# A change to a kernel

A Trainium2 kernel in raw Bass. Each change is traced through the code before it is run; then its result is given, and at the end why.

## The inputs

From the reference program:

~~~python
D_MODEL = 2048
BATCH = 1
SEQ = 512
DEPTH = 2
W_CONV = D_MODEL // 2
HEAD_DIM = 64
N_Q_HEADS = (D_MODEL // 2) // HEAD_DIM
N_KV_HEADS = N_Q_HEADS // 4
GQA_GROUP = N_Q_HEADS // N_KV_HEADS
W_ATT = N_Q_HEADS * HEAD_DIM
W_KV = N_KV_HEADS * HEAD_DIM
W_MIX = W_CONV + W_ATT
IN_SPLITS = [W_CONV, W_CONV, W_CONV, W_ATT, W_KV, W_KV, W_ATT]
W_IN = sum(IN_SPLITS)
CONV_WIDTH = 31
CONV_PAD = CONV_WIDTH // 2
WINDOW = 128
BLK = 128
NUM_BUCKETS = 32
MAX_DISTANCE = 128
PLE_DIM = 256
EPS = 1e-6
NEG = -1e30
DEPTH_2 = 1
N_MIXERS = 3
NORM_EPS = 1e-6
NEG_INF = -1e30
TINY = 1e-30
Q_BLOCK = 128
N_BUCKETS = 32
BUCKET_MAX_DIST = 2048
N_BIAS_HEADS = 16
LRU_WIDTH = D_MODEL
LRU_BLOCKS = 8
LRU_BLOCK_W = LRU_WIDTH // LRU_BLOCKS
CONV_W = 4
LRU_C = 8.0
DIL_PATTERNS = ((128, 1), (512, 4), (2048, 16))
N_DIL = len(DIL_PATTERNS)
DIL_HEADS = 16
DIL_HEAD_DIM = 64
DIL_WIDTH = DIL_HEADS * DIL_HEAD_DIM
DIL_IN_COLS = N_DIL * 3 * DIL_WIDTH + DIL_WIDTH
NSA_HEADS = 16
WIN = 512
def setup_inputs(seed=0):
    out = dict(first_inputs(seed))
    for name, value in second_inputs(seed + 1).items():
        if name != "x":
            out[name + "_2"] = value
    return out
def setup_inputs(seed=0):
    import zlib
    import numpy as np
    out = dict(_drawn_inputs(seed))
    spreads = {}
    factors = {'norm_g': 5.199,
     'conv_b': 3.633,
     'cln_g': 6.242,
     'cln_b': 6.936,
     'sink': 8.0,
     'pe_g': 15.867,
     'a_b_r_2': 40.429,
     'a_b_i_2': 8.0,
     'a_conv_b_2': 2.743}
    for name, (base, spread) in spreads.items():
        noise = np.random.default_rng([zlib.crc32(name.encode()), seed]).standard_normal(out[name].shape)
        drawn = base * np.exp(spread * noise) if base else spread * noise
        out[name] = jnp.asarray(drawn.astype(out[name].dtype))
    for name, factor in factors.items():
        out[name] = (out[name] * factor).astype(out[name].dtype)
    return out
~~~

## The kernel

This version passes the check below. Parts that the changes do not touch are left out, as marked.

~~~python
import concourse.bass as bass
from concourse import mybir
from contextlib import ExitStack, contextmanager
D = 2048
S = 512
P = 128
NT = D // P
DEPTH = 2
WC = D // 2
CT = WC // P
DH = 64
HQ, HKV, GQ = 16, 4, 4
TAPS = 31
MID = TAPS // 2
BLK = 128
NB = S // BLK
PK = 2
TAPS2 = 4
# ... lines 19 to 21 left out
UT = 8
UW = UT * P
RING = 4
A_U, KV_U, Z_U, OUT_U, PE_U, PG_U = 48, 8, 32, 32, 4, 32
# ... lines 26 to 30 left out
PG0 = PE0 + PE_U
LAYER_U = PG0 + PG_U
# ... lines 33 to 35 left out
XB0 = B0
# ... lines 37 to 41 left out
N_KV, N_Z, N_OUT, N_PG, LAYER_N = 24, 28, 44, 60, 76
NB0 = DEPTH * LAYER_N
# ... lines 44 to 47 left out
V_PEG, V_CB, V_LG, V_LB, V_SINK, V_CW = 0, 16, 24, 32, 40, 56
LV_W = V_CW + CT * TAPS
W_FG, W_PRE, W_POST, W_CB, W_BR, W_BI, W_LAM, W_CW = (16 * i for i in range(8))
W_NORM = W_CW + NT * TAPS2
# ... lines 52 to 54 left out
class Steps:
    def __init__(self, eng, sem):
        self.eng, self.sem, self.base, self.n = eng, sem, 0, 0
    def did(self, ins):
        ins.then_inc(self.sem, 1)
        self.n += 1
    def settle(self, back=0):
        self.eng.wait_ge(self.sem, self.base + (self.n - back))
    @contextmanager
    def loop(self, lo, hi, per):
        base, n = self.base, self.n
        with self.eng.Fori(lo, hi) as i:
            self.base, self.n = base + (i * per + (n - lo * per) if per else n), 0
            yield i
            assert self.n == per, (self.n, per)
        self.base, self.n = base, n + per * (hi - lo)
def pair_of(n):
    t, b = n // NB, n % NB
    lo, hi = max(0, b - 1), min(NB, b + 2)
    return t, b, t // GQ, lo, hi - lo
def build(nc, x, pin, lvec, vec2, relb, onehot, band, eye, w, out):
# ... lines 76 to 78 left out
    with ctx:
# ... lines 80 to 83 left out
        def tl(buf, t):
            return buf[:, bass.ds(t * S, S)]
        H = sb("H", NT * S)
# ... lines 87 to 93 left out
        WH = sb("WH", RING * UW, R32)
        WL = sb("WL", RING * UW, R32)
        Y = sb("Y", NT * S)
        a2 = sb("a2", 6 * S)
        T = sb("T", 6 * S)
        acc = sb("acc", S)
        rs = sb("rs", S)
        ident = sb("ident", P)
        ones = sb("ones", P)
        lv = sb("lv", LV_W)
        v2 = sb("v2", V2_W)
# ... lines 105 to 107 left out
        praw = a2[:, 0:PK * S]
        XCH0, XCL0, XCH1, XCL1 = (nc.alloc_sbuf_tensor_at(n, [P, 2 * S], R32, offset=nc.lookup_mloc(H).addr + (XC + 2 * i) * S * 4)
                                  for i, n in enumerate(("XCH0", "XCL0", "XCH1", "XCL1")))
        XCH, XCL = (XCH0, XCH1), (XCL0, XCL1)
        PH, PL = (nc.alloc_sbuf_tensor_at(n, [P, PK * S], R32, offset=nc.lookup_mloc(a2).addr + (1 + i) * PK * S * 4)
                  for i, n in enumerate(("PH", "PL")))
        banks = [ctx.enter_context(nc.psum_tensor(n, [P, S], F))
                 for n in ("acc0", "acc1", "att", "stat", "sc0", "sc1", "tr0", "tr1")]
# ... lines 116 to 121 stand in the diff
        line_dram = nc.dram_tensor("bias_line", [HQ, S], F)
        bias_dram = nc.dram_tensor("bias_band", [HQ, P, 3 * BLK], F).ap()
        raw_in = [sem(f"raw_in{s}") for s in range(RING)]
        wh_ready = sem("wh_ready")
        wl_ready = sem("wl_ready")
        w_used = sem("w_used")
        h_in = [sem(f"h_in{c}") for c in range(4)]
        h_out = [sem(f"h_out{c}") for c in range(4)]
# ... lines 130 to 137 left out
        tile_out = sem("tile_out")
        h_ready = sem("h_ready")
        hsq_ready = sem("hsq_ready")
        hsum_ready = sem("hsum_ready")
# ... lines 142 to 144 left out
        stat_done = sem("stat_done")
        root_ready = sem("root_ready")
        ones_ready = sem("ones_ready")
        fsq_ready = sem("fsq_ready")
        fsum_ready = sem("fsum_ready")
# ... lines 150 to 176 left out
        e_out = sem("e_out")
        esq_ready = sem("esq_ready")
        esum_ready = sem("esum_ready")
        g_th = sem("g_th")
# ... lines 181 to 201 left out
        def _(sp):
            def load(v, s):
                sp.dma_start(raw[:, s * UW:(s + 1) * UW],
                             w[bass.ds(v, 1)].rearrange("a p n -> (a p) n")).then_inc(raw_in[s], 16)
            def units(first, lo, hi, order=(0, 1, 2, 3)):
                with sp.Fori(0, (hi - lo) // RING) as i:
                    for s in range(RING):
                        sp.wait_ge(wl_ready, first + (i * RING + (lo + s + 1)))
# ... lines 210 to 212 left out
            def h_dma(c, store):
                part = slice(c * 4 * S, (c + 1) * 4 * S)
                if store:
                    sp.dma_start(h_spill[:, part], H[:, part]).then_inc(h_out[c], 16)
                else:
                    sp.dma_start(H[:, part], h_spill[:, part]).then_inc(h_in[c], 16)
# ... lines 219 to 222 left out
            def load_x(c):
                sp.dma_start(H[:, c * 4 * S:(c + 1) * 4 * S], x[:, c * 4 * S:(c + 1) * 4 * S]).then_inc(h_in[c], 16)
            load(0, 0)
            sp.dma_start(v2[:, :], vec2).then_inc(vec2_in, 16)
# ... lines 227 to 247 left out
            sp.dma_start(bias_dram, bass.AP(line_dram, P - 1, [[S, HQ], [-1, P], [1, 3 * BLK]])).then_inc(line_out, 16)
            for ly in range(DEPTH):
                u0 = ly * LAYER_U
                sp.wait_ge(hsum_ready, ly * NT + NT)
                sp.dma_start(lv[:, :], lvec[bass.ds(ly, 1)].rearrange("a p n -> (a p) n")).then_inc(lv_in, 16)
# ... lines 253 to 262 left out
                for c in range(4):
                    sp.wait_ge(h_out[c], ly * 16 + 16)
# ... lines 265 to 277 left out
            for c in range(4):
                sp.wait_ge(h_out[c], DEPTH * 16 + 16)
                h_dma(c, False)
            sp.dma_start(praw, pin[DEPTH]).then_inc(p_in, 16)
            units(B0, WO0 - B0, UNITS - B0 - RING)
            for lo, hi in ((0, 4), (4, 8), (8, 12), (12, 14), (14, 16)):
                sp.wait_ge(o_ready, hi)
                sp.dma_start(out[:, lo * S:hi * S], H[:, lo * S:hi * S]).then_inc(out_sent, 16)
            sp.wait_ge(out_sent, 5 * 16)
        @block.gpsimd
        def _(pool):
            def lows(lo, hi):
                with pool.Fori(lo // RING, hi // RING) as i:
                    for s in range(RING):
                        pool.wait_ge(wh_ready, i * RING + (s + 1))
# ... lines 293 to 297 left out
            for t in range(1, NT, 2):
                pool.tensor_tensor(tl(Y, t), tl(Y, t), rs[:, :], ALU.mult).then_inc(o_scaled, 1)
            lows(WP0 + RING, UNITS)
        @block.scalar
        def _(act):
# ... lines 303 to 305 left out
            def prep(first, v):
                act.wait_ge(raw_in[v % RING], first * (16 // RING) + 16 * (v // RING + 2))
                act.wait_ge(w_used, first + (v + 1))
                high(v % RING)
            def prep_loop(first, lo, n, i, per):
                act.wait_ge(raw_in[n % RING], first * (16 // RING) + (i * (16 * per // RING) + 16 * ((lo + n) // RING + 2)))
                act.wait_ge(w_used, first + (i * per + (lo + n + 1)))
                high(n % RING)
# ... lines 314 to 317 left out
            def xhigh(t, src, scale=1.0):
                act.activation(tl(XH, t), src, ACT.Copy, scale=scale).then_inc(xh_ready, 1)
            def root(dst, count, mean):
                act.wait_ge(stat_done, count)
                act.activation(dst, N[:, :], ACT.Sqrt, bias=eps[:, 0:1], scale=mean).then_inc(root_ready, 1)
            def norm_col(n, t):
                return v2[:, bass.ds(n * NT + (W_NORM + t), 1)]
# ... lines 325 to 332 left out
            for t in range(NT):
# ... lines 334 to 336 left out
                if t >= 3:
                    act.wait_ge(hsum_ready, t - 2)
                act.activation(tl(T, 3 + t % 3), tl(H, t), ACT.Square).then_inc(hsq_ready, 1)
            act.wait_ge(norm_ready, 1)
            for ly in range(DEPTH):
                u0 = ly * LAYER_U
                n0 = ly * LAYER_N
                root(rs[:, :], ly * 4 + 1, 1.0 / D)
                with act.Fori(0, CT // 2) as i:
                    for h in range(2):
                        for k in range(6):
                            prep_loop(u0, A0, 6 * h + k, i, 12)
                            if k == 2:
                                act.wait_ge(tile_out, n0 + (i * 6 + (3 * h + 1 + 2)))
                                act.activation(tl(T, h), tl(T, h), ACT.Tanh).then_inc(glu_th, 1)
# ... lines 352 to 355 left out
                for t in range(CT):
# ... lines 357 to 359 left out
                    act.activation(tl(T, t % 2), tl(Y, t), ACT.Square).then_inc(ysq_ready, 1)
# ... lines 361 to 365 left out
                for j in range(2):
                    act.wait_ge(vtr_done, ly * 2 + (j + 1))
                    act.activation(H[:, VT * S:(VT + 2) * S].rearrange("p (t c) -> p t c", t=NB)[:, :, j * P:(j + 1) * P],
                                   TR[j][:, :].rearrange("p (t c) -> p t c", t=NB), ACT.Copy).then_inc(v_ready, 1)
# ... lines 370 to 386 left out
                for n, u in enumerate(UNIT_AT):
                    if u is not None:
                        if u == Z_U - 1:
                            act.wait_ge(w_used, u0 + OUT0)
# ... lines 391 to 394 left out
                        if u % 2 == 1:
                            j = u // 2
                            act.wait_ge(tile_out, n0 + (N_Z + j + 1 + 2))
                            act.activation(tl(T, 2 + j % 2), tl(T, j % 2), ACT.Tanh).then_inc(z_th, 1)
# ... lines 399 to 402 left out
                    if u is not None and u % 2 == 0 and u // 2 < CT:
                        act.wait_ge(ln_ready, ly * CT + (u // 2 + 1))
                        act.activation(tl(T, 5), tl(Y, u // 2), ACT.Tanh).then_inc(ln_th, 1)
                prep(u0, OUT0 - 1)
                for t in range(2, NT):
                    act.wait_ge(y_ready, ly * NT + (t + 1))
                    xhigh(t, tl(Y, t))
# ... lines 410 to 412 left out
                preps(u0, OUT0 + 16, PE0)
                for t in range(NT):
                    if t % 4 == 3:
                        prep(u0, PE0 + t // 4)
                    else:
                        act.wait_ge(e_done, ly * 12 + (t // 4 * 3 + t % 4 + 1))
                    act.activation(tl(Y, t), FOUR[t % 4][:, :], ACT.Copy, scale=0.5).then_inc(e_out, 1)
# ... lines 420 to 463 stand in the diff
            act.wait_ge(fvar_ready, 1)
            act.activation(rs[:, :], tl(T, 4), ACT.Sqrt, bias=eps[:, 0:1], scale=1.0 / D).then_inc(root_ready, 1)
            prep(B0, 2)
            prep(B0, 3)
            preps(B0, 4, 16)
            act.wait_ge(lam_ready, 1)
            act.activation(T[:, 4 * S:4 * S + NT], T[:, 4 * S:4 * S + NT], ACT.Exp, scale=-1.0).then_inc(lam_exp, 1)
            preps(B0, 16, RG0 - B0)
            la, ti, dk = (lambda m: tl(a2, m)), (lambda m: tl(a2, 2 + m)), (lambda m: tl(a2, 4 + m))
            for c in range(4):
                act.wait_ge(h_out[c], DEPTH * 16 + 16)
            def xc_high(g):
                for m in range(2):
                    act.wait_ge(xc_ready, 2 * g + m + 1)
                    act.activation(tl(XCH[g % 2], m), tl(Y, 2 * g + m), ACT.Copy).then_inc(xch_ready, 1)
            xc_high(0)
            for g in range(GROUPS):
                k = RG0 - B0 + GROUP_U * g
                def gate_tanh(m):
                    act.wait_ge(tile_out, NB0 + 16 + 2 * g + m + 1 + 2)
                    act.activation(tl(T, 2 + m), tl(T, m), ACT.Tanh).then_inc(gt_th, 1)
                prep(B0, k)
                if g + 1 < GROUPS:
                    xc_high(g + 1)
                act.wait_ge(w_used, B0 + k + 2)
# ... lines 489 to 499 left out
                for m in range(2):
                    act.activation(la(m), la(m), ACT.Tanh, scale=-1.0).then_inc(lru_exp, 1)
                act.wait_ge(lru_exp, 6 * g + 2)
                for m in range(2):
                    act.activation(ti(m), dk(m), ACT.Square).then_inc(lru_exp, 1)
# ... lines 505 to 512 left out
            act.wait_ge(w_used, WO0)
# ... lines 514 to 516 left out
            def osquares(lo, hi):
                with act.Fori(lo, hi) as i:
                    for j in range(2):
                        prep_loop(B0, WO0 - B0, 2 * j, i, 4)
                        prep_loop(B0, WO0 - B0, 2 * j + 1, i, 4)
                        act.wait_ge(tile_out, i * 2 + (NB0 + 32 + j + 1))
                        act.activation(tl(T, j), G[j][:, :], ACT.Square).then_inc(osq_ready, 1)
            osquares(0, 4)
            act.wait_ge(p_in, DEPTH * 16 + 16)
# ... lines 526 to 528 left out
            for t in range(NT):
                if t % 4 == 3:
                    prep(B0, WP0 - B0 + t // 4)
                else:
                    act.wait_ge(e_done, DEPTH * 12 + (t // 4 * 3 + t % 4 + 1))
                if t >= 4:
                    act.wait_ge(h2_ready, t - 3)
                act.activation(tl(T, 2 + t) if t < 4 else tl(Y, t - 4), FOUR[t % 4][:, :], ACT.Copy,
                               scale=0.5).then_inc(e_out, 1)
# ... lines 538 to 542 left out
            def wgate(first, j, i=0):
                act.wait_ge(tile_out, i * 2 + (NB0 + 48 + first + j + 1 + 2))
                act.activation(tl(T, j), tl(T, j), ACT.Tanh).then_inc(wg_th, 1)
# ... lines 546 to 553 left out
        def _(dve):
            chain = Steps(dve, dve_chain)
            did, settle = chain.did, chain.settle
            def col(v, c):
                return v[:, bass.ds(c, 1)]
            def stt(out_, in0, scalar, in1, op0, op1):
                return dve.scalar_tensor_tensor(out_, in0, scalar, in1, op0, op1)
            def xlow(t, src, count, scale=1.0):
                dve.wait_ge(xh_ready, count)
                stt(tl(XL, t), src, scale, tl(XH, t).bitcast(F), ALU.mult, ALU.subtract).then_inc(xl_ready, 1)
            def inv_rms(dst, count):
                dve.wait_ge(root_ready, count)
                did(dve.reciprocal(dst, dst))
            dve.memset(eps[:, :], EPS).then_inc(tile_out, 1)
            did(dve.memset(rs[:, :], 0.0))
            dve.memset(acc[:, :], 0.0).then_inc(tile_out, 1)
            dve.wait_ge(vec2_in, 16)
            pre2 = v2[:, W_NORM + DEPTH * NT:W_NORM + (DEPTH + 1) * NT]
            dve.tensor_tensor(pre2, pre2, v2[:, W_PRE:W_PRE + NT], ALU.mult).then_inc(norm_ready, 1)
            dve.wait_ge(tile_out, 2)
            for t in range(NT):
                xlow(t, tl(H, t), t + 1, v2[:, W_NORM + t:W_NORM + t + 1])
                if t == 3:
                    dve.wait_ge(line_mm, 1)
                    dve.tensor_tensor(T[0:HQ, 2 * S:3 * S], SC[0][0:HQ, :], T[0:HQ, S:2 * S], ALU.add).then_inc(line_ready, 1)
                    dve.memset(ones[:, :], 1.0).then_inc(ones_ready, 1)
            for t in range(NT):
                part = acc if t % 2 == 0 else rs
                dve.wait_ge(hsq_ready, t + 1)
                if t >= 2:
                    dve.wait_ge(hsum_ready, t - 1)
                add = dve.tensor_tensor(part[:, :], part[:, :], tl(T, 3 + t % 3), ALU.add)
                if t < NT - 1:
                    add.then_inc(hsum_ready, 1)
                else:
                    did(add)
            settle()
            dve.wait_ge(hsum_ready, NT - 1)
            dve.tensor_tensor(acc[:, :], acc[:, :], rs[:, :], ALU.add).then_inc(hsum_ready, 1)
            dve.wait_ge(norm_ready, 1)
            for ly in range(DEPTH):
                u0 = ly * LAYER_U
                n0 = ly * LAYER_N
                x0 = ly * (3 * NT)
                def taken(n):
# ... lines 599 to 606 stand in the diff
                        t = i * 2 + h
                        u = i * 12 + 6 * h
                        n = i * 6 + 3 * h
                        a, val = TR[h], SC[1]
                        y = tl(Y, t)
                        taken(u + 2)
                        stt(tl(T, h), G[h % 2][:, :], 0.5, rs[:, :], ALU.mult, ALU.mult).then_inc(tile_out, 1)
                        taken(u + 4)
                        stt(val[:, :], G[(h + 1) % 2][:, :], 0.5, rs[:, :], ALU.mult, ALU.mult).then_inc(tile_out, 1)
                        dve.wait_ge(glu_th, ly * CT + (t + 1))
                        dve.wait_ge(tile_out, n0 + (n + 2 + 2))
                        did(stt(a[:, :], tl(T, h), 1.0, val[:, :], ALU.add, ALU.mult))
                        settle()
                        dve.wait_ge(lv_in, ly * 16 + 16)
                        wcol = lambda j: col(lv, t * TAPS + (V_CW + j))
                        did(dve.tensor_scalar(y, a[:, :], wcol(MID), col(lv, t + V_CB), ALU.mult, ALU.add))
                        c2 = tl(T, 3)
                        did(dve.tensor_scalar(c2[:, 1:S], a[:, 0:S - 1], wcol(MID - 1), None, ALU.mult))
                        did(dve.memset(c2[:, 0:1], 0.0))
                        side = [j for j in range(TAPS) if j not in (MID, MID - 1)]
                        for k, j in enumerate(side):
                            lo, hi = max(0, MID - j), min(S, S + MID - j)
                            dst = y if k % 2 == 0 else c2
                            settle(1)
                            did(stt(dst[:, lo:hi], a[:, lo + j - MID:hi + j - MID], wcol(j), dst[:, lo:hi],
# ... lines 632 to 637 stand in the diff
                        did(dve.tensor_tensor(y, y, c2, ALU.add))
                        settle()
                        did(dve.tensor_tensor(VB[:, :], VB[:, :], y, ALU.add))
                settle()
                dve.tensor_copy(acc[:, :], VB[:, :]).then_inc(ysum_ready, 1)
                for j in range(2):
                    taken(KV0 + 2 * j + 2)
                    dve.tensor_tensor(tl(H, KT + j), G[j][:, :], rs[:, :], ALU.mult).then_inc(tile_out, 1)
                dve.wait_ge(stat_done, ly * 4 + 2)
                did(dve.tensor_scalar(tl(T, 4), N[:, :], 1.0 / WC, None, ALU.mult))
                did(dve.memset(acc[:, :], 0.0))
                settle()
                for t in range(CT):
                    dve.tensor_tensor(tl(Y, t), tl(Y, t), tl(T, 4), ALU.subtract).then_inc(yc_ready, 1)
                def vsum(t):
# ... lines 653 to 655 left out
                    dve.tensor_tensor(acc[:, :], acc[:, :], tl(T, t % 2), ALU.add).then_inc(vsum_ready, 1)
                for t in range(CT):
                    vsum(t)
                def values(j):
                    taken(KV0 + 4 + 2 * j + 2)
                    dve.tensor_tensor(tl(H, PT + j), G[j][:, :], rs[:, :], ALU.mult).then_inc(tile_out, 1)
# ... lines 662 to 675 left out
                def scores(n):
                    t, b, _, lo, nk = pair_of(n)
# ... lines 678 to 683 left out
                    for hh in range(2):
                        off = 3 * S + (t % 2 * 2 + hh) * 3 * BLK + (BLK if b == 0 else 0)
                        dve.tensor_tensor_reduce(pbuf(n)[:, hh * 3 * BLK:hh * 3 * BLK + nk * BLK],
                                                 SC[hh][:, 0:nk * BLK], a2[:, off:off + nk * BLK], 1.0,
                                                 lv[:, h0 + hh:h0 + hh + 1],
                                                 ALU.add, ALU.max, st[:, hh:hh + 1]).then_inc(scores_taken, 1)
# ... lines 690 to 692 left out
                def finish(n):
# ... lines 694 to 700 left out
                    for hh in range(2):
                        pb = pbuf(n)[:, hh * 3 * BLK:hh * 3 * BLK + keys]
                        ins = dve.tensor_scalar(pb, pb, st[:, 10 + hh:11 + hh], None, ALU.mult)
                        ins.then_inc(probs_ready, 1)
                def att_out(n):
                    t, b, _, _, _ = pair_of(n)
                    dve.wait_ge(pv_done, ly * PAIRS + (n + 1))
                    dve.tensor_copy(tl(H, QT + t)[:, b * BLK:(b + 1) * BLK], VB[:, 0:BLK]).then_inc(att_ready, 1)
# ... lines 709 to 716 left out
                for n, u in enumerate(UNIT_AT):
# ... lines 718 to 726 left out
                    if u is not None and u % 2 == 1:
# ... lines 728 to 730 left out
                        taken(Z0 + 2 * j + 2)
                        stt(tl(T, j % 2), G[j % 2][:, :], 0.5, rs[:, :], ALU.mult, ALU.mult).then_inc(tile_out, 1)
                    if 3 <= n < PAIRS + 3:
                        att_out(n - 3)
                for t in range(NT):
                    if t == 2:
                        silu(NT - 1)
                    xlow(t, tl(Y, t), x0 + (NT + t + 1))
                def add_out(i, j):
# ... lines 740 to 742 left out
                    taken(i * 8 + (OUT0 + j // 2 * 4 + 3 + j % 2))
                    dve.tensor_tensor(tl(H, t), tl(H, t), OUT_BANKS[j][:, :], ALU.add).then_inc(tile_out, 1)
                with chain.loop(0, 2, 0) as i:
                    for j in range(4):
                        add_out(i, j)
                dve.wait_ge(ph_ready, ly + 1)
                dve.tensor_tensor(PL[:, :], praw, PH[:, :].bitcast(F), ALU.subtract).then_inc(pl_ready, 1)
                with chain.loop(2, 4, 0) as i:
                    for j in range(4):
                        add_out(i, j)
# ... lines 753 to 806 stand in the diff
            settle()
            dve.wait_ge(stat_done, DEPTH * 4 + 2)
            did(dve.tensor_tensor(tl(T, 4), VB[:, :], rs1, ALU.mult))
            settle()
            dve.tensor_tensor(tl(T, 4), tl(T, 4), rs1, ALU.mult).then_inc(fvar_ready, 1)
            inv_rms(rs[:, :], DEPTH * 3 + 2)
            settle()
# ... lines 814 to 838 stand in the diff
            settle()
            dve.tensor_tensor(e_, lam, q_, ALU.max).then_inc(lam_ready, 1)
            did(dve.tensor_scalar(der[:, NT:2 * NT], v2[:, W_BR:W_BR + NT], 0.5, None, ALU.mult))
            did(dve.tensor_scalar(der[:, 2 * NT:3 * NT], v2[:, W_BI:W_BI + NT], 0.5, None, ALU.mult))
            dve.wait_ge(lam_exp, 1)
            did(dve.tensor_scalar(s_, e_, 2.0, None, ALU.add))
            settle()
            did(dve.reciprocal(s_, s_))
# ... lines 847 to 852 left out
            did(dve.tensor_scalar(p_, q_, 1.0 / (2 * TERMS + 1), 1.0 / (2 * TERMS - 1), ALU.mult, ALU.add))
            settle()
            for k in range(TERMS - 2, -1, -1):
                did(dve.tensor_tensor(p_, p_, q_, ALU.mult))
                settle()
                did(dve.tensor_scalar(p_, p_, 1.0 / (2 * k + 1), None, ALU.add))
                settle()
            did(stt(p_, p_, 2.0, s_, ALU.mult, ALU.mult))
            did(dve.tensor_scalar(q_, lam, -1.0, 0.0, ALU.mult, ALU.max))
            settle()
# ... lines 863 to 869 stand in the diff
            def xc_low(g):
                for m in range(2):
                    dve.wait_ge(xch_ready, 2 * g + m + 1)
                    dve.tensor_tensor(tl(XCL[g % 2], m), tl(Y, 2 * g + m), tl(XCH[g % 2], m).bitcast(F),
                                      ALU.subtract).then_inc(xcl_ready, 1)
            xc_low(0)
            for g in range(GROUPS):
                y = lambda m: tl(Y, 2 * g + m)
                u = RG0 + GROUP_U * g
                def halved(m):
                    dve.wait_ge(w_used, u + (3 if m == 0 else 5))
                    stt(tl(T, m), G[m][:, :], 0.5, rs[:, :], ALU.mult, ALU.mult).then_inc(tile_out, 1)
                def silu(m):
                    dve.wait_ge(gt_th, 2 * g + m + 1)
                    did(stt(tl(T, 2 + m), tl(T, 2 + m), 1.0, tl(T, m), ALU.add, ALU.mult))
# ... lines 885 to 889 left out
                for m in range(2):
                    dve.tensor_scalar(la(m), la(m), 1.0, der[:, 2 * g + m:2 * g + m + 1], ALU.add,
                                      ALU.mult).then_inc(la_ready, 1)
                for m in range(2):
                    stt(y(m), ti(m), 1.0, y(m), ALU.add, ALU.mult).then_inc(la_ready, 1)
                halved(0)
                dve.wait_ge(lru_exp, 6 * g + 6)
                for m in range(2):
                    stt(la(m), ti(m), 1.0, la(m), ALU.add, ALU.mult).then_inc(var_ready, 1)
# ... lines 899 to 916 left out
            def oloop(lo, hi):
                with chain.loop(lo, hi, 2) as i:
                    for j in range(2):
                        t = i * 2 + j
                        for c in range(4):
                            dve.wait_ge(h_in[c], DEPTH * 16 + 32)
                        did(stt(tl(H, t), tl(H, t), col(v2, t + W_FG), rs1, ALU.mult, ALU.mult))
                        dve.wait_ge(osq_ready, t + 1)
                        dve.tensor_tensor(acc[:, :], acc[:, :], tl(T, j), ALU.add).then_inc(osum_ready, 1)
                        dve.tensor_scalar(tl(Y, t), G[j][:, :], col(v2, t + W_POST), None, ALU.mult).then_inc(tile_out, 1)
                        dve.wait_ge(osum_ready, t + 1)
            oloop(0, 4)
            dve.wait_ge(ph_ready, DEPTH + 1)
            dve.tensor_tensor(PL[:, :], praw, PH[:, :].bitcast(F), ALU.subtract).then_inc(pl_ready, 1)
            oloop(4, 8)
            dve.wait_ge(root_ready, DEPTH * 3 + 3)
            dve.reciprocal(rs[:, :], rs[:, :]).then_inc(ors_ready, 1)
# ... lines 934 to 936 left out
            for t in range(NT + LAG):
                if t < NT:
# ... lines 939 to 943 left out
                    dve.tensor_tensor(tl(H, t), tl(H, t), tl(Y, t), ALU.add).then_inc(h2_ready, 1)
# ... lines 945 to 947 left out
            def wloop(lo, hi, e):
                with chain.loop(lo, hi, 2) as i:
                    for j in range(2):
                        t = i * 2 + j
                        dve.wait_ge(w_used, i * 4 + (WG0 + 2 * j + 2))
                        dve.tensor_scalar(tl(T, j), G[j][:, :], 0.5, None, ALU.mult).then_inc(tile_out, 1)
# ... lines 954 to 956 left out
                        dve.tensor_tensor(tl(H, t), tl(H, t), tl(T, j), ALU.add).then_inc(o_ready, 1)
            dve.wait_ge(e_out, DEPTH * NT + 4)
            wloop(0, 2, lambda t: tl(T, t + 2))
            dve.wait_ge(e_out, DEPTH * NT + NT)
            wloop(2, 8, lambda t: tl(Y, t - 4))
        @block.tensor
        def _(pe):
# ... lines 964 to 968 left out
            def unit(u, s, half, bank, x_first=None):
                pe.wait_ge(wl_ready, u + 1)
                for k in range(UT):
                    kt = half * UT + k
                    if x_first is not None:
                        pe.wait_ge(xl_ready, x_first + (kt + 1))
                    last = three(bank[:, :], s, k, tl(XH, kt), tl(XL, kt), kt == 0, kt == NT - 1)
                last.then_inc(w_used, 1)
            def pair_unit(u, s, half, two, x_first):
                pe.wait_ge(wl_ready, u + 2)
                for k in range(UT):
                    kt = half * UT + k
                    first, final = kt == 0, kt == NT - 1
                    if x_first is not None:
                        pe.wait_ge(xl_ready, x_first + (kt + 1))
                    cols = [slice((s + b) * UW + k * P, (s + b) * UW + (k + 1) * P) for b in range(2)]
                    for b in range(2):
                        pe.matmul(two[b][:, :], WH[:, cols[b]], tl(XH, kt), start=first, stop=False)
                    for b in range(2):
                        pe.matmul(two[b][:, :], WH[:, cols[b]], tl(XL, kt), start=False, stop=False)
                    for b in range(2):
                        low = pe.matmul(two[b][:, :], WL[:, cols[b]], tl(XH, kt), start=False, stop=final)
                        if k == UT - 1:
                            low.then_inc(w_used, 1)
            def tile(n, u, s, bank, x_first=None):
                pe.wait_ge(tile_out, n + 1)
                unit(u, s, 0, bank, x_first)
                unit(u + 1, s + 1, 1, bank, x_first)
            def two_tiles(n, u, x_first):
                tile(n, u, 0, G[0], x_first)
                tile(n + 1, u + 2, 2, G[1])
# ... lines 1000 to 1005 stand in the diff
            pe.matmul(SC[0][0:HQ, :], ones[0:32, 0:HQ], T[0:32, 0:S], start=True, stop=True).then_inc(line_mm, 1)
            pe.wait_ge(ident_in, 16)
            def embed(first, n, sums):
                for t in range(NT):
                    j, c = t // 4, t % 4
                    if c == 0:
                        pe.wait_ge(wl_ready, first + (j + 1))
                    if t >= 4:
                        pe.wait_ge(e_out, n * NT + (t - 3))
                    for k in range(PK):
                        last = three(FOUR[c][:, :], j, PK * c + k, tl(PH, k), tl(PL, k), k == 0, k == PK - 1)
                    last.then_inc(e_done if c < 3 else w_used, 1)
                    if t == 1 and sums is not None:
                        pe.wait_ge(osum_ready, sums)
                        stat()
            for ly in range(DEPTH):
                u0 = ly * LAYER_U
                n0 = ly * LAYER_N
                x0 = ly * (3 * NT)
                for k in range(6):
                    pe.wait_ge(tile_out, n0 + (k + 1))
                    unit(u0 + 2 * k, 2 * k % RING, 0, G[k % 2], x0 if k == 0 else None)
                    if k == 1:
                        pe.wait_ge(ones_ready, 1)
                        pe.wait_ge(hsum_ready, ly * NT + NT)
# ... lines 1031 to 1035 left out
                for k in range(4):
                    u = u0 + (KV0 + 2 * k)
                    pe.wait_ge(tile_out, n0 + (N_KV + k + 1))
# ... lines 1039 to 1046 left out
                pe.wait_ge(tile_out, n0 + (N_Z + 2))
# ... lines 1048 to 1052 left out
                def scores(n):
                    t, b, kt, lo, nk = pair_of(n)
# ... lines 1055 to 1073 left out
                def values(n):
                    _, _, kt, lo, nk = pair_of(n)
# ... lines 1076 to 1085 left out
                for n, u in enumerate(UNIT_AT):
                    for kt in range(Z_CUTS[n], Z_CUTS[n + 1]):
                        v, k = kt // UT, kt % UT
                        if kt % NT == 0:
                            pe.wait_ge(tile_out, n0 + (N_Z + kt // NT + 1))
                        if k == 0:
                            pe.wait_ge(wl_ready, u0 + (Z0 + v + 1))
                        last = three(G[kt // NT % 2][:, :], v % RING, k, tl(XH, kt % NT), tl(XL, kt % NT),
                                     kt % NT == 0, kt % NT == NT - 1)
                        if k == UT - 1:
                            last.then_inc(w_used, 1)
# ... lines 1097 to 1099 left out
                        values(n - 3)
                    if 2 <= n < PAIRS + 2:
                        turn(n - 2)
                with pe.Fori(0, NT // 4) as i:
                    for h in range(2):
                        pe.wait_ge(tile_out, n0 + (i * 4 + (N_OUT + 2 * h)))
                        pair_unit(u0 + (i * 8 + (OUT0 + 4 * h)), 0, 0, OUT_BANKS[2 * h:2 * h + 2], x0 + NT if h == 0 else None)
                        pair_unit(u0 + (i * 8 + (OUT0 + 4 * h + 2)), 2, 1, OUT_BANKS[2 * h:2 * h + 2], x0 + NT if h == 0 else None)
# ... lines 1108 to 1125 stand in the diff
                    n = r * (2 * RING) + (NB0 + 16 + 2 * g)
                    u = r * (GROUP_U * RING) + (RG0 + k)
                    for j in range(GROUP_U):
                        s = (k + j) % RING
                        if j == 1:
                            pe.wait_ge(wl_ready, u + 2)
                            pe.wait_ge(xcl_ready, r * (2 * RING) + (2 * g + 2))
                            for c in range(4):
                                for q in range(2):
                                    last = three(FOUR[c][:, :], s, 2 * c + q, tl(XCH[g % 2], q), tl(XCL[g % 2], q), q == 0, q == 1)
                            last.then_inc(w_used, 1)
                        else:
                            m, h = ((0, 0), None, (0, 1), (1, 0), (1, 1))[j]
                            if h == 0:
                                pe.wait_ge(tile_out, n + (m + 1))
                            unit(u + j, s, h, G[m])
            tiles(NB0 + 32, WO0, xb + NT, NT)
            pe.wait_ge(pl_ready, DEPTH + 1)
            embed(WP0, DEPTH, NT)
            tiles(NB0 + 48, WG0, xb + 2 * NT, NT)
# ... lines 1146 to 1228 left out
~~~

## The check

Each version is built for the chip and then run in the instruction-level simulator with its race detector on. The run must end, and the outputs must be finite and agree with the reference within bounds. A version can fail by a data race, a semaphore race, a deadlock, NaN or inf, wrong values, a read of memory that it has not written, or a refusal by the build. The simulator fills memory that was never written with NaN and refuses most reads of bytes that still belong to an earlier tile.

## Change 1, to the kernel above

~~~diff
--- before.py
+++ after.py
@@ -116,6 +116,7 @@
         G, VB, N, SC, TR = banks[0:2], banks[2], banks[3], banks[4:6], banks[6:8]
         FOUR = banks[4:8]
         OUT_BANKS = (FOUR[0], FOUR[1], G[0], G[1])
+        QUAD = (G[0], G[1], SC[0], SC[1])
         def pbuf(n):
             return H[:, AR * S:AR * S + 6 * BLK] if n % 3 == 2 else a2[:, n % 3 * 6 * BLK:(n % 3 + 1) * 6 * BLK]
         h_spill = nc.dram_tensor("h_spill", [P, NT * S], F).ap()
@@ -420,44 +421,47 @@
                     if t == 0:
                         act.wait_ge(tile_out, n0 + (N_PG + 2))
                     xhigh(t, tl(H, t))
+                act.wait_ge(e_out, ly * NT + NT)
                 for t in range(NT):
-                    if t % 8 == 0:
+                    if t in (7, 13):
                         prep(u0, PG0 + t // 8)
-                    if t == 0:
-                        act.wait_ge(e_out, ly * NT + NT)
                     if t >= 2:
                         act.wait_ge(esum_ready, ly * NT + (t - 1))
                     act.activation(tl(T, 2 + t % 2), tl(Y, t), ACT.Square).then_inc(esq_ready, 1)
                 prep(u0, PG0 + 2)
                 prep(u0, PG0 + 3)
                 root(rs[:, :], ly * 4 + 4, 4.0 / D)
-                def gate(first, j, slot, i=0):
-                    act.wait_ge(tile_out, n0 + (i * 2 + (N_PG + first + j + 1 + 2)))
-                    act.activation(tl(T, slot), tl(T, slot), ACT.Tanh).then_inc(g_th, 1)
-                def square(first, j, i=0):
-                    t = i * 2 + (first + j)
-                    act.wait_ge(h_ready, ly * NT + (i * 2 + (first + j + 1)))
-                    act.activation(tl(T, 2 + (first + j) % 2), tl(H, t), ACT.Square).then_inc(hsq_ready, 1)
-                    act.wait_ge(fsum_ready, ly * (NT + 1) + (i * 2 + (first + j + 1)))
-                    act.activation(tl(T, 5), tl(H, t), ACT.Square,
-                                   scale=v2[:, bass.ds(t + W_FG, 1)]).then_inc(fsq_ready, 1)
-                gate(0, 0, 0)
-                gate(0, 1, 1)
-                square(0, 0)
-                with act.Fori(0, NT // 2 - 1) as i:
-                    for j in range(2):
-                        prep_loop(u0, PG0 + 4, 2 * j, i, 4)
-                        act.wait_ge(hsum_ready, ly * NT + (i * 2 + (NT + j)))
-                        square(1, j, i)
-                        gate(2, j, j, i)
-                        prep_loop(u0, PG0 + 4, 2 * j + 1, i, 4)
-                for t in range(NT):
+                def gate(t):
+                    act.wait_ge(tile_out, n0 + (N_PG + t + 1 + 2))
+                    act.activation(tl(T, t % 2), tl(T, t % 2), ACT.Tanh).then_inc(g_th, 1)
+                def square(t):
+                    act.wait_ge(h_ready, ly * NT + (t + 1))
+                    act.wait_ge(hsum_ready, ly * NT + (NT + t - 1))
+                    act.activation(tl(T, 2 + t % 2), tl(H, t), ACT.Square).then_inc(hsq_ready, 1)
+                    if ly == DEPTH - 1:
+                        if t:
+                            act.wait_ge(fsum_ready, t)
+                        act.activation(tl(T, 5), tl(H, t), ACT.Square,
+                                       scale=v2[:, W_FG + t:W_FG + t + 1]).then_inc(fsq_ready, 1)
+                gate(0)
+                gate(1)
+                square(0)
+                for t in range(2, NT):
+                    prep(u0, PG0 + 2 * t)
+                    square(t - 1)
                     if t == NT - 1:
-                        act.wait_ge(h_ready, ly * NT + NT)
-                    xhigh(t, tl(H, t), norm_col(ly + 1, t))
-                act.wait_ge(hsum_ready, ly * NT + (2 * NT - 2))
-                square(NT - 1, 0)
-            act.wait_ge(fsum_ready, DEPTH * (NT + 1))
+                        for k in range(UT):
+                            xhigh(k, tl(H, k), norm_col(ly + 1, k))
+                    gate(t)
+                    if t < NT - 1:
+                        prep(u0, PG0 + 2 * t + 1)
+                act.wait_ge(w_used, u0 + LAYER_U)
+                for k in range(UT, NT - 1):
+                    xhigh(k, tl(H, k), norm_col(ly + 1, k))
+                prep(u0, PG0 + 2 * NT - 1)
+                act.wait_ge(h_ready, ly * NT + NT)
+                xhigh(NT - 1, tl(H, NT - 1), norm_col(ly + 1, NT - 1))
+                square(NT - 1)
             prep(B0, 0)
             root(tl(T, 5), DEPTH * 4 + 1, 1.0 / D)
             prep(B0, 1)
@@ -599,8 +603,6 @@
                     dve.wait_ge(w_used, u0 + n)
                 inv_rms(rs[:, :], ly * 3 + 1)
                 settle()
-                for c in range(4):
-                    dve.wait_ge(h_out[c], ly * 16 + 16)
                 did(dve.memset(VB[:, :], 0.0))
                 with chain.loop(0, CT // 2, 2 * A_STEPS) as i:
                     for h in range(2):
@@ -632,6 +634,8 @@
                                     ALU.mult, ALU.add))
                             if k == 18:
                                 taken(u + 6)
+                                for c in range(4):
+                                    dve.wait_ge(h_out[c], ly * 16 + 16)
                                 stt(tl(H, t + QT), G[h % 2][:, :], DH ** -0.5, rs[:, :],
                                     ALU.mult, ALU.mult).then_inc(tile_out, 1)
                         settle()
@@ -753,54 +757,74 @@
                 dve.wait_ge(tile_out, n0 + (N_PG + 2))
                 for t in range(NT):
                     xlow(t, tl(H, t), x0 + (2 * NT + t + 1))
-                did(dve.memset(acc[:, :], 0.0))
-                settle()
                 for t in range(NT):
                     dve.wait_ge(esq_ready, ly * NT + (t + 1))
+                    if t == 0:
+                        dve.tensor_copy(VB[:, :], tl(T, 2)).then_inc(esum_ready, 1)
+                    else:
+                        dve.wait_ge(esum_ready, ly * NT + t)
+                        dst = VB if t < NT - 1 else acc
+                        dve.tensor_tensor(dst[:, :], VB[:, :], tl(T, 2 + t % 2), ALU.add).then_inc(esum_ready, 1)
+                ers, es, fs = N, TR[0], TR[1]
+                def halve(t):
+                    taken(PG0 + 2 * t + 2)
+                    dve.tensor_scalar(tl(T, t % 2), QUAD[t % 4][:, :], 0.5, None, ALU.mult).then_inc(tile_out, 1)
+                def scaled(t):
                     if t:
-                        dve.wait_ge(esum_ready, ly * NT + t)
-                    dve.tensor_tensor(acc[:, :], acc[:, :], tl(T, 2 + t % 2), ALU.add).then_inc(esum_ready, 1)
-                def halve(t0, j, i=0):
-                    taken(i * 4 + (PG0 + 2 * (t0 + j) + 2))
-                    dve.tensor_scalar(tl(T, j), G[j][:, :], 0.5, None, ALU.mult).then_inc(tile_out, 1)
-                def scaled(t0, j, i=0):
-                    t = i * 2 + (t0 + j)
-                    did(stt(tl(Y, t), tl(Y, t), col(lv, t + V_PEG), rs[:, :], ALU.mult, ALU.mult))
-                def gated(t0, j, i=0):
-                    t = i * 2 + (t0 + j)
-                    dve.wait_ge(g_th, ly * NT + (i * 2 + (t0 + j + 1)))
-                    did(stt(tl(T, j), tl(T, j), 1.0, tl(Y, t), ALU.add, ALU.mult))
+                        dve.wait_ge(h_ready, ly * NT + t)
+                    did(stt(es[:, :], tl(Y, t), lv[:, V_PEG + t:V_PEG + t + 1], ers[:, :], ALU.mult, ALU.mult))
+                def gated(t):
+                    dve.wait_ge(g_th, ly * NT + (t + 1))
                     settle()
-                    dve.tensor_tensor(tl(H, t), tl(H, t), tl(T, j), ALU.add).then_inc(h_ready, 1)
-                def sums(t0, j, i=0):
-                    dve.wait_ge(hsq_ready, ly * NT + (i * 2 + (NT + t0 + j + 1)))
-                    dve.wait_ge(hsum_ready, ly * NT + (i * 2 + (NT + t0 + j)))
-                    dve.tensor_tensor(acc[:, :], acc[:, :], tl(T, 2 + j), ALU.add).then_inc(hsum_ready, 1)
-                    dve.wait_ge(fsq_ready, ly * NT + (i * 2 + (t0 + j + 1)))
-                    dve.wait_ge(fsum_ready, ly * (NT + 1) + (i * 2 + (t0 + j + 1)))
-                    dve.tensor_tensor(tl(T, 4), tl(T, 4), tl(T, 5), ALU.add).then_inc(fsum_ready, 1)
-                halve(0, 0)
-                halve(0, 1)
-                inv_rms(rs[:, :], ly * 3 + 3)
-                did(dve.memset(acc[:, :], 0.0))
-                dve.memset(tl(T, 4), 0.0).then_inc(fsum_ready, 1)
+                    did(stt(es[:, :], tl(T, t % 2), 1.0, es[:, :], ALU.add, ALU.mult))
+                    settle()
+                    dve.tensor_tensor(tl(H, t), tl(H, t), es[:, :], ALU.add).then_inc(h_ready, 1)
+                def sums(t):
+                    dve.wait_ge(hsq_ready, ly * NT + (NT + t + 1))
+                    if t == 0:
+                        dve.tensor_copy(VB[:, :], tl(T, 2)).then_inc(hsum_ready, 1)
+                    else:
+                        dve.wait_ge(hsum_ready, ly * NT + (NT + t))
+                        dst = VB if t < NT - 1 else acc
+                        dve.tensor_tensor(dst[:, :], VB[:, :], tl(T, 2 + t % 2), ALU.add).then_inc(hsum_ready, 1)
+                    if ly == DEPTH - 1:
+                        dve.wait_ge(fsq_ready, t + 1)
+                        if t == 0:
+                            dve.tensor_copy(fs[:, :], tl(T, 5)).then_inc(fsum_ready, 1)
+                        else:
+                            dve.wait_ge(fsum_ready, t)
+                            dst = fs[:, :] if t < NT - 1 else tl(T, 4)
+                            dve.tensor_tensor(dst, fs[:, :], tl(T, 5), ALU.add).then_inc(fsum_ready, 1)
+                def next_low(t):
+                    xlow(t, tl(H, t), x0 + (3 * NT + t + 1), col(v2, ly * NT + (W_NORM + NT + t)))
+                halve(0)
+                halve(1)
+                dve.wait_ge(root_ready, ly * 3 + 3)
+                did(dve.reciprocal(ers[:, :], rs[:, :]))
                 settle()
-                scaled(0, 0)
-                scaled(0, 1)
-                settle()
-                gated(0, 0)
-                gated(0, 1)
-                with chain.loop(0, NT // 2 - 1, 4) as i:
-                    for j in range(2):
-                        sums(0, j, i)
-                        scaled(2, j, i)
-                        halve(2, j, i)
-                        settle()
-                        gated(2, j, i)
-                for t in range(NT):
-                    xlow(t, tl(H, t), x0 + (3 * NT + t + 1), col(v2, ly * NT + (W_NORM + NT + t)))
-                sums(NT - 2, 0)
-                sums(NT - 2, 1)
+                scaled(0)
+                gated(0)
+                scaled(1)
+                gated(1)
+                for t in range(2, NT):
+                    if t < NT - 1:
+                        halve(t)
+                        scaled(t)
+                        sums(t - 2)
+                        gated(t)
+                    else:
+                        sums(t - 2)
+                        for k in range(6):
+                            next_low(k)
+                        halve(t)
+                        next_low(6)
+                        next_low(7)
+                        scaled(t)
+                        gated(t)
+                        for k in range(8, NT):
+                            next_low(k)
+                        sums(t - 1)
+                        sums(t)
             xb = DEPTH * 3 * NT
             rs1 = tl(T, 5)
             inv_rms(rs1, DEPTH * 3 + 1)
@@ -814,25 +838,25 @@
             did(dve.tensor_tensor(rs[:, :], rs[:, :], rs1, ALU.mult))
             settle()
             def conv_loop(lo, hi):
-                with chain.loop(lo, hi, 2 * (TAPS2 - 1)) as i:
-                    for j in range(2):
-                        t = i * 2 + j
-                        dve.wait_ge(w_used, i * 4 + (XB0 + 2 * j + 2))
-                        dve.tensor_tensor(tl(T, j), G[j][:, :], rs[:, :], ALU.mult).then_inc(tile_out, 1)
-                        dve.wait_ge(tile_out, i * 2 + (NB0 + j + 1 + 2))
+                with chain.loop(lo, hi, 4 * (TAPS2 - 1)) as i:
+                    for j in range(4):
+                        t = i * 4 + j
+                        dve.wait_ge(w_used, i * 8 + (XB0 + 2 * j + 2))
+                        dve.tensor_tensor(tl(T, j % 2), QUAD[j][:, :], rs[:, :], ALU.mult).then_inc(tile_out, 1)
+                        dve.wait_ge(tile_out, i * 4 + (NB0 + j + 1 + 2))
                         y = tl(Y, t)
-                        did(dve.tensor_scalar(y, tl(T, j), col(v2, t * TAPS2 + (W_CW + TAPS2 - 1)), col(v2, t + W_CB),
+                        did(dve.tensor_scalar(y, tl(T, j % 2), col(v2, t * TAPS2 + (W_CW + TAPS2 - 1)), col(v2, t + W_CB),
                                               ALU.mult, ALU.add))
                         for k in range(TAPS2 - 2, -1, -1):
                             back = TAPS2 - 1 - k
                             settle()
-                            ins = stt(y[:, back:S], tl(T, j)[:, 0:S - back], col(v2, t * TAPS2 + (W_CW + k)), y[:, back:S],
+                            ins = stt(y[:, back:S], tl(T, j % 2)[:, 0:S - back], col(v2, t * TAPS2 + (W_CW + k)), y[:, back:S],
                                       ALU.mult, ALU.add)
                             if k:
                                 did(ins)
                             else:
                                 ins.then_inc(xc_ready, 1)
-            conv_loop(0, 4)
+            conv_loop(0, 2)
             lam = v2[:, W_LAM:W_LAM + NT]
             e_, s_, q_, p_ = (T[:, 4 * S + NT * i:4 * S + NT * (i + 1)] for i in range(4))
             did(dve.tensor_scalar(q_, lam, -1.0, None, ALU.mult))
@@ -863,7 +887,7 @@
             did(dve.tensor_tensor(p_, p_, q_, ALU.add))
             settle()
             did(dve.tensor_scalar(der[:, 0:NT], p_, -LRU_C / 2, None, ALU.mult))
-            conv_loop(4, 8)
+            conv_loop(2, 4)
             la, ti, dk = (lambda m: tl(a2, m)), (lambda m: tl(a2, 2 + m)), (lambda m: tl(a2, 4 + m))
             for c in range(4):
                 dve.wait_ge(h_out[c], DEPTH * 16 + 16)
@@ -1000,6 +1024,14 @@
             def tiles(n, u, x_first, count, lo=0):
                 with pe.Fori(lo, count // 2) as i:
                     two_tiles(n + i * 2, u + i * 4, x_first)
+            def quad_tile(n, u, j, x_first=None):
+                pe.wait_ge(tile_out, n + (j - 1))
+                unit(u + 2 * j, 2 * j % RING, 0, QUAD[j], x_first)
+                unit(u + (2 * j + 1), (2 * j + 1) % RING, 1, QUAD[j], x_first)
+            def quads(n, u, lo, hi=NT // 4):
+                with pe.Fori(lo, hi) as i:
+                    for j in range(4):
+                        quad_tile(n + i * 4, u + i * 8, j)
             def stat():
                 pe.matmul(N[:, :], ones[:, :], acc[:, :], start=True, stop=True).then_inc(stat_done, 1)
             pe.wait_ge(relb_in, 48)
@@ -1108,18 +1140,25 @@
                 pe.wait_ge(tile_out, n0 + (N_OUT + 16))
                 pe.wait_ge(pl_ready, ly + 1)
                 embed(u0 + PE0, ly, None)
-                two_tiles(n0 + N_PG, u0 + PG0, x0 + 2 * NT)
+                pe.wait_ge(tile_out, n0 + (N_PG + 2))
+                quad_tile(n0 + N_PG, u0 + PG0, 0, x0 + 2 * NT)
+                quad_tile(n0 + N_PG, u0 + PG0, 1)
                 pe.wait_ge(esum_ready, ly * NT + NT)
                 stat()
-                tiles(n0 + N_PG, u0 + PG0, x0 + 2 * NT, NT, 1)
+                for j in (2, 3):
+                    pe.wait_ge(e_out, ly * NT + (NT - 4 + j - 1))
+                    quad_tile(n0 + N_PG, u0 + PG0, j)
+                quads(n0 + N_PG, u0 + PG0, 1)
             xb = DEPTH * 3 * NT
-            tile(NB0, XB0, 0, G[0], xb)
+            quad_tile(NB0, XB0, 0, xb)
             pe.wait_ge(hsum_ready, DEPTH * NT + NT)
             stat()
-            pe.wait_ge(fsum_ready, DEPTH * (NT + 1))
+            pe.wait_ge(fsum_ready, NT)
             pe.matmul(VB[:, :], ones[:, :], tl(T, 4), start=True, stop=True).then_inc(stat_done, 1)
-            tile(NB0 + 1, XB0 + 2, 2, G[1])
-            tiles(NB0, XB0, xb, NT, 1)
+            for j in range(1, 4):
+                quad_tile(NB0, XB0, j)
+            quads(NB0, XB0, 1)
+            pe.wait_ge(tile_out, NB0 + 16 + 2)
             with pe.Fori(0, GROUPS // RING) as r:
                 for g in range(RING):
                     k = GROUP_U * g
~~~

### Trace

1. Hunks in order.
 - Line 119: new alias `QUAD = (G[0], G[1], SC[0], SC[1])`.
 - ACT, per layer: the `e_out` wait moves up, preps are re-timed, and `gate`, `square` and the next-layer `xhigh` are unrolled. `fsq` runs only in the last layer. The wait `fsum_ready, DEPTH * (NT + 1)` before `root(tl(T, 5), ...)` is removed.
 - DVE, layer start: the `h_out` waits move to the `k == 18` site.
 - DVE, PLE tail: accumulators become `VB` and `fs=TR[1]`. Scratch becomes `es=TR[0]` and `ers=N`.
 - DVE, conv loop: four tiles per trip over `QUAD`.
 - PE: `quad_tile` and `quads` are added, the gate and XB tiles use them, the `fsum_ready` target becomes `NT`, and a wait is added before the gate groups.

2. Does bank reuse over four banks hold? `tile_out` carries 2 from the opening memsets, so `halve(t)` makes it n0+60+t+3. Tile t needs `halve(t-4)`, which is n0+60+t-1. `quad_tile` waits `n + (j - 1)`, plus 4i through `n`, giving exactly that: t=4 waits n0+63, t=15 waits n0+74. For XB, j=0 waits NB0-1, which is `halve(12)` of the last layer (76(ly+1)-1), and j=3 waits NB0+2, `halve(15)`. The counts agree.

3. First gate trip: SC0 and SC1 are also `FOUR[0]` and `FOUR[1]`, filled last by embed t=12 and t=13. PE waits `e_out` for 13 at j=2 and 14 at j=3, which are those evacuations. Tiles 0 and 1 follow `tile_out, n0 + (N_PG + 2)`, so all sixteen `add_out` calls have left G0 and G1.

4. TR0, TR1 and N as DVE scratch. TR0 and TR1 are `FOUR[2]` and `FOUR[3]`. ACT's squares start after its own `e_out` wait for 16, and DVE follows `esq_ready`, so both are evacuated. N is overwritten after `root_ready, ly*3+3`, when ACT has read it. Each DVE instruction takes at most one PSUM tensor: `stt(es, Y, lv, ers)` has only `ers`, and `tensor_tensor(H, H, es)` only `es`. The Trainium skill's PSUM page allows VectorE one such input and 4-byte writes, so the operands are legal.

5. Is VB seeded before it is read? t=0 uses `tensor_copy(VB, tl(T, 2))` in both sums. t=15 writes `acc`, which PE's `stat()` reads after the full count. `fs` likewise starts by copy and ends in `tl(T, 4)`. No unwritten read appears.

6. Weight ring: `prep(v)` fills unit v+4 after unit v is used. ACT calls PG0+0 and +1 at square trips 7 and 13, then +2 and +3, then 4,5 at t=2 up to 28,29 at t=14, then 30, and finally 31. The sequence is unbroken. PE needs only the four units already in the ring before `esum_ready`, so the root is reachable.

7. Deadlock trial at t=2: DVE does `halve(2)`, `scaled(2)`, `sums(0)`, `gated(2)`. `sums(0)` needs `square(0)`, issued before ACT's loop. `gated(2)` needs `gate(2)`, after `square(1)`, which needs `h_ready` 2 from `gated(1)` and in the last layer `fsum_ready` 1 from `sums(0)`. Each lies earlier. At t=15, `next_low(0..5)` needs `xhigh`, issued after `square(14)`; that needs `gated(14)` and `fsum_ready` 14 from `sums(13)`, just ahead on DVE. `gate(15)` then waits `halve(15)`, which waits PE only. The chain moves.

8. Are XH and XL overwritten early? `xhigh(0..7)` follows `prep(u0, PG0+30)`, whose `w_used` is first+PG0+31: tile 15's first half is finished. XH 8..15 follow `w_used, u0 + LAYER_U`. XL follows through `xh_ready`. Closed.

9. T2 and T3: `square(t)` waits `hsum_ready` NT+t-1, meaning `sums(t-2)` has read the buffer. T0 and T1: `halve(t)` follows `scaled(t-1)`, whose `h_ready` covers `gated(t-2)`. Both hold.

10. Moved `h_out` waits: before `k == 18` the printed DVE writes go to VB, T, SC1, TR, Y and acc; the first printed H write is the `stt` right after the waits. When the stores are issued is in lines left out.

11. Conv: each tile makes 3 `did` calls, so 4*(TAPS2-1)=12 per trip agrees with `chain.loop`. `w_used` advances 8 and `tile_out` 4 per trip. The gate groups use SC again only after NB0+18, the sixteenth evacuation.

12. The removed ACT wait protected T5. What now orders `root(tl(T, 5), DEPTH * 4 + 1, ...)`, which writes T5, after DVE's last read of T5?
 - That read is `dve.tensor_tensor(dst, fs[:, :], tl(T, 5), ALU.add)` at t=15, issued after the sixteenth `hsum_ready` add and after `fsq_ready` reaches 16.
 - ACT posts that `fsq_ready`, runs `prep(B0, 0)`, then waits `stat_done` for DEPTH*4+1.
 - PE posts that count after `hsum_ready, DEPTH*NT+NT` alone; its `fsum_ready, NT` wait stands after that `stat()`.

13. Could another wait carry `fsum_ready` 16 to ACT? `prep(B0,0)` waits `raw_in` and `w_used` B0+1. That unit needs `tile_out` NB0-1, `wl_ready` and `xl_ready`, all reachable before `sums(15)` ends, since every `next_low` precedes `sums(14)`. ACT's own last `fsum_ready` wait is for 15. DVE's next step, `inv_rms(rs1)`, waits for this very root. The body of `high` is left out, but the same helper runs from the first layer on, before any `fsum_ready` exists.

14. So with `hsum_ready` at 48, PE may produce the statistic and ACT may write T5 while DVE is still reading it for the sixteenth sum. DVE's queue order does not hold ACT: the skill's architecture page says engines are independent and need a semaphore between them. In likely timing the matmul is slower than one DVE add, so values may come out right; the access pair remains unordered. The old `fsum_ready` wait was exactly this edge.

15. Weighing: bank rotation, PSUM scratch, ring order and the unrolled handshake check out on the printed lines. The one fault found is the write-after-read on T5 at the end of the last layer, missing its edge on every schedule. No deadlock or build fault precedes it in the printed code. The forecast is a data race reported between ACT's Sqrt into `tl(T, 5)` and DVE's final `fs` addition.

Verdict before the run: it fails with a data race (chance of passing: 14 in 100).

### Result

The version failed with a data race.

~~~text
RaceCondition: Single-core race (core 0)
WRITE(T) without proper synchronization with prior op READ(T) which is DVE instruction #1951, but this WRITE is only synchronized with DVE instructions through #1950.
Prior Instruction I-8066 : DVE TensorTensor wait:S[fsum_ready]>=15 out=[dt.float32@T_set+2048:[[3072, 128], [1, 512]]] in=[dt.float32@tr1_set:[[512, 128], [1, 512]], dt.float32@T_set+2560:[[3072, 128], [1, 512]]] op=AluOpType.add  update:S[fsum_ready]++1
Current Instruction I-3213 : ACT Activation wait:S[stat_done]>=9 out=[dt.float32@T_set+2560:[[3072, 128], [1, 512]]] in=[dt.float32@stat_set:[[512, 128], [1, 512]], dt.float32@eps_set:[[1, 128], [1, 1]], 0.00048828125, 0] func=ActivationFunctionType.Sqrt  update:S[root_ready]++1
~~~

## Trying a fix

Steps 12 to 14 found this fault. DVE #1951 is the sixteenth `fs` addition, reading `tl(T, 5)` at `T_set+2560`; ACT's Sqrt waits only `stat_done` 9, covering DVE through #1950. ACT needs `fsum_ready` at `NT` before `root(tl(T, 5), ...)`.

~~~diff
--- before.py
+++ after.py
@@ -464,4 +464,5 @@
                 square(NT - 1)
             prep(B0, 0)
+            act.wait_ge(fsum_ready, NT)
             root(tl(T, 5), DEPTH * 4 + 1, 1.0 / D)
             prep(B0, 1)
~~~

Only the last layer posts `fsum_ready`, once for each of its sixteen tiles, so `NT` is reached exactly when DVE has finished its final read of `tl(T, 5)`. That addition needs `fsq_ready` 16, which ACT posts in `square(NT - 1)` before the new wait, so no cycle arises. The remaining risk is a second fault, perhaps in left-out lines, that the first stop hid; the other printed scratch reuses hold. Chance of passing: 88 in 100.

The patched version passed the check.

The pass confirms that the printed wait supplies the missing order; it was not run on a chip. The patch cures the fault and gives up only the overlap of ACT's Sqrt with the unfinished read. By the printed code, moving PE's `fsum_ready` wait before `stat()` would also serve (not run). The cause's "sixteenth `fs` addition" is false: `if t == 0` uses `tensor_copy`, so it is the fifteenth addition and the sixteenth post.

## Why change 1 failed

A write needs an order, direct or through other engines, that covers another engine's last read of its bytes; one that reaches back only to an earlier instruction of the reading engine is not enough. The rule is the message's; the Trainium skill's architecture page likewise calls unsynchronized access a real hazard. Before the change, `act.wait_ge(fsum_ready, DEPTH * (NT + 1))` held this edge. A chip could overwrite T5 mid-read and spoil the final variance (not run).

The trace in hindsight. The verdict was right, and for the real cause. Steps 12 to 14 decided it.

Step 1, which lists the next-layer `xhigh` among the unrolled parts, is false there: it already stood in a Python `for t in range(NT)` loop, and the change only splits and moves it.

Step 10, "VB, T, SC1, TR, Y and acc", is false: `inv_rms(rs[:, :], ly * 3 + 1)` also writes `rs`, and the layer's `acc` copy comes after the loop. Neither touches H.

Step 12, "after `hsum_ready, DEPTH*NT+NT` alone", is false: `quad_tile(NB0, XB0, 0, xb)` stands before `stat()` with its own waits, as step 13 then lists. Its "sixteenth `hsum_ready` add" is false too: `sums(0)` posts with a copy, so the sixteenth post of the layer's `sums` is the fifteenth add.

Step 14's "matmul is slower than one DVE add" is a guess. Steps 10 and 13 lean on left-out lines (`h_out` stores, `high`).

The patched version, which adds only one wait, settles the other doubts for the simulator.

To carry over. When one engine writes a buffer that another engine reads, check whether the waits before the write, directly or through other engines, cover that last read or reach back only to an earlier instruction of the reading engine, as `hsum_ready` does here with the add before the `fsum_ready` add.
